# A change to a kernel

A Trainium2 kernel in Tile. Each change is traced through the code before it is run; then its result is given, and at the end why.

## The inputs

From the reference program:

~~~python
D_MODEL = 1024
BATCH = 1
SEQ = 256
DEPTH = 2
HEAD_DIM = 64
Q_BLOCK = 128
ROPE_THETA = 10000.0
EPS = 1e-6
NSA_HEADS = 8
NSA_KV_GROUPS = 2
NSA_CMP_LEN = 32
NSA_CMP_STRIDE = 16
NSA_CMP_HIDDEN = 128
NSA_SEL_LEN = 64
NSA_SEL_TOPK = 16
NSA_WINDOW = 512
FORCE_SCORE = 1e9
NSA_WIDTH = NSA_HEADS * HEAD_DIM
NSA_KV_WIDTH = NSA_KV_GROUPS * HEAD_DIM
FOX_HEADS = 8
FOX_WIDTH = FOX_HEADS * HEAD_DIM
MEM_LEN = 256
MEM_HEADS = 4
MEM_HEAD_DIM = 128
MEM_WIDTH = MEM_HEADS * MEM_HEAD_DIM
N_BRANCH = 3
IN_SPLITS = (NSA_WIDTH, 6 * NSA_KV_WIDTH, 3 * NSA_HEADS, NSA_WIDTH,
             3 * FOX_WIDTH, FOX_HEADS, FOX_WIDTH,
             MEM_WIDTH, MEM_WIDTH,
             N_BRANCH * D_MODEL)
IN_WIDTH = sum(IN_SPLITS)
kernel_name = 'hybrid_nsa_fox_memory_block'
_drawn_inputs = setup_inputs
def setup_inputs(seed: int = 0) -> dict:
    key = jax.random.key(seed)
    ks = jax.random.split(key, 24)
    f32 = jnp.float32
    L = DEPTH
    def nrm(k, shape, scale):
        return jax.random.normal(k, shape, f32) * scale
    def gain(k, shape):
        return 1.0 + 0.05 * jax.random.normal(k, shape, f32)
    cmp_in = NSA_CMP_LEN * HEAD_DIM
    return {
        'x': nrm(ks[0], (BATCH, SEQ, D_MODEL), 1.0),
        'mem': nrm(ks[1], (BATCH, MEM_LEN, D_MODEL), 1.0),
        'norm_g': gain(ks[2], (L, D_MODEL)),
        'mem_norm_g': gain(ks[3], (L, D_MODEL)),
        'w_in': nrm(ks[4], (L, D_MODEL, IN_WIDTH), D_MODEL ** -0.5),
        'nsa_q_norm': gain(ks[5], (L, HEAD_DIM)),
        'nsa_k_norm': gain(ks[6], (L, 3, HEAD_DIM)),
        'cmp_pe_k': nrm(ks[7], (L, NSA_CMP_LEN, HEAD_DIM), 0.1),
        'cmp_w1_k': nrm(ks[8], (L, cmp_in, NSA_CMP_HIDDEN), cmp_in ** -0.5),
        'cmp_w2_k': nrm(ks[9], (L, NSA_CMP_HIDDEN, HEAD_DIM), NSA_CMP_HIDDEN ** -0.5),
        'cmp_pe_v': nrm(ks[10], (L, NSA_CMP_LEN, HEAD_DIM), 0.1),
        'cmp_w1_v': nrm(ks[11], (L, cmp_in, NSA_CMP_HIDDEN), cmp_in ** -0.5),
        'cmp_w2_v': nrm(ks[12], (L, NSA_CMP_HIDDEN, HEAD_DIM), NSA_CMP_HIDDEN ** -0.5),
        'fox_q_norm': gain(ks[13], (L, HEAD_DIM)),
        'fox_k_norm': gain(ks[14], (L, HEAD_DIM)),
        'fox_f_bias': jax.random.uniform(ks[15], (L, FOX_HEADS), f32, 1.0, 4.0),
        'mem_q_norm': gain(ks[16], (L, MEM_HEAD_DIM)),
        'mem_k_norm': gain(ks[17], (L, MEM_HEAD_DIM)),
        'w_mem_kv': nrm(ks[18], (L, D_MODEL, 2 * MEM_WIDTH), D_MODEL ** -0.5),
        'w_branch_a': nrm(ks[19], (L, NSA_WIDTH, D_MODEL), NSA_WIDTH ** -0.5),
        'w_branch_b': nrm(ks[20], (L, FOX_WIDTH, D_MODEL), FOX_WIDTH ** -0.5),
        'w_branch_m': nrm(ks[21], (L, MEM_WIDTH, D_MODEL), MEM_WIDTH ** -0.5),
        'w_out': nrm(ks[22], (L, D_MODEL, D_MODEL), D_MODEL ** -0.5),
    }
def setup_inputs(seed=0):
    import zlib
    import numpy as np
    out = dict(_drawn_inputs(seed))
    spreads = {}
    factors = {'norm_g': 3.022,
     'mem_norm_g': 8.0,
     'nsa_q_norm': 8.0,
     'nsa_k_norm': 8.0,
     'cmp_pe_k': 8.0,
     'cmp_pe_v': 4.378,
     'fox_q_norm': 8.0,
     'fox_k_norm': 8.0,
     'mem_q_norm': 8.0,
     'mem_k_norm': 8.0}
    for name, (base, spread) in spreads.items():
        noise = np.random.default_rng([zlib.crc32(name.encode()), seed]).standard_normal(out[name].shape)
        drawn = base * np.exp(spread * noise) if base else spread * noise
        out[name] = __import__('jax').numpy.asarray(drawn.astype(out[name].dtype))
    for name, factor in factors.items():
        out[name] = (out[name] * factor).astype(out[name].dtype)
    return out
~~~

## The kernel

This version passes the check below. Parts that the changes do not touch are left out, as marked.

~~~python
from contextlib import ExitStack
import numpy as np
import concourse.bass as bass
import concourse.tile as tile
from concourse import mybir
from concourse._compat import with_exitstack
F32 = mybir.dt.float32
F32R = mybir.dt.float32r
AF = mybir.ActivationFunctionType
ALU = mybir.AluOpType
AXX = mybir.AxisListType.X
D = 1024
T = 256
NT = 2
NEG = -1e30
EPS = 1e-6
C_Q, C_K1, C_K2, C_SA = 0, 512, 1024, 1304
C_FQ, C_FK, C_FV, C_F, C_SB = 1816, 2328, 2840, 3352, 3360
C_MQ, C_SM, C_MG = 3872, 4384, 4896
def shape_constants():
    half = 32
    inv = (10000.0 ** (-np.arange(half, dtype=np.float32) / np.float32(half))).astype(np.float32)
# ... lines 23 to 25 left out
    sin2 = np.concatenate([-sin, sin], 1).reshape(NT, 128, 64).transpose(1, 0, 2)
    ident = np.eye(128, dtype=np.float32)
    p = np.arange(128)
    ntri = -(p[:, None] <= p[None, :]).astype(np.float32)
# ... lines 30 to 35 left out
    cm = np.where(p[None, :] <= p[:, None], 0.0, NEG).astype(np.float32)
    parts = [ident, cos2, sin2, ntri, even, odd, cmask, bmask, cm]
    cst = np.concatenate([a.reshape(128, -1) for a in parts], 1).astype(np.float32)
    return np.ascontiguousarray(cst)
def bcast(ap, parts, offset, n):
    return bass.AP(tensor=ap.tensor, offset=ap.offset + offset, ap=[[0, parts], [1, n]])
@with_exitstack
def hybrid_kernel(ctx: ExitStack, tc, I, cst_d, out_d):
    nc = tc.nc
    sb = ctx.enter_context(tc.tile_pool(name="sb", bufs=1))
    ps = ctx.enter_context(tc.tile_pool(name="ps", bufs=1, space=bass.MemoryType.PSUM))
    def S(shape, tag, bufs=1, dt=F32):
        return sb.tile(shape, dt, tag=tag, name=tag, bufs=bufs)
    def bank(tag, bufs):
        return lambda: ps.tile([128, 512], F32, tag=tag, name=tag, bufs=bufs)
    pmm, pS, pT, pO = bank("mm", 4), bank("S", 1), bank("T", 2), bank("O", 1)
    def T2():
        return S([128, 520], "t2", bufs=5)
    def split_rows(w, c0, n):
        k = w.shape[0]
        return [[w[r:r + 256, c0:c0 + n]] for r in range(0, k, 256)]
    def stream():
        def mkv(l):
            return split_rows(I["w_mem_kv"][l], 0, 512) + split_rows(I["w_mem_kv"][l], 512, 512)
        out = mkv(0)
        for l in range(2):
            w = I["w_in"][l]
            out += split_rows(w, C_K1, 512)
            out += [a + b for a, b in zip(split_rows(w, C_K2, 280), split_rows(w, C_F, 8))]
            out += split_rows(w, C_Q, 512) + [a + ["grd"] for a in split_rows(w, C_SA, 512)]
            cw = [[I[f"cmp_w1_{nm}"][l][r:r + 1024, :]] for nm in ("k", "v") for r in (0, 1024)]
            for a, b in zip(split_rows(w, C_FK, 512), cw):
                out += [a, b]
            for c in (C_FQ, C_FV, C_MQ, C_SB, C_SM, C_MG, C_MG + 512):
                out += split_rows(w, c, 512)
            for i, nm in enumerate("abm"):
                if i:
                    out += split_rows(w, C_MG + i * D, 512) + split_rows(w, C_MG + i * D + 512, 512)
                for n in (0, 512):
                    wb = I[f"w_branch_{nm}"][l]
                    if i == 0:
                        out += [[wb[g * 256 + r:g * 256 + r + 128, n:n + 512] for g in range(2)] for r in (0, 128)]
                    else:
                        out += split_rows(wb, n, 512)
            o0, o1 = split_rows(I["w_out"][l], 0, 512), split_rows(I["w_out"][l], 512, 512)
            out += o0[:2] + o1[:2] + o0[2:] + o1[2:]
            if l == 0:
                out += mkv(1)
        return out
    W = stream()
    loaded, parts = [], []
    RAW, LEAD, WB = 3, 1, 2
    def load_w():
        if len(loaded) == len(W):
            return
        spec = [c for c in W[len(loaded)] if c != "grd"]
        raw = S([128, 1024], "wraw", bufs=RAW)
        if spec[0].shape[0] == 128:
            v, n = raw.rearrange("p (k f) -> p k f", k=2), 512
# ... lines 95 to 107 left out
    def split_w():
# ... lines 109 to 111 left out
        k = v.shape[1]
        wh = S([128, 1024], "whi", bufs=WB, dt=F32R).rearrange("p (k f) -> p k f", k=k)
        wl = S([128, 1024], "wlo", bufs=WB, dt=F32R).rearrange("p (k f) -> p k f", k=k)
        if "grd" in W[len(parts)]:
            for j in range(2):
# ... lines 117 to 126 left out
    def next_w():
        q = used[0]
        used[0] += 1
        while len(parts) < min(q + 1 + LEAD, len(W)):
            while len(loaded) < min(len(parts) + RAW, len(W)) and len(loaded) <= len(parts):
                load_w()
            split_w()
        return parts[q]
    clock = [0]
    conts, units, pipe = [], [], [None, None]
    def later(d, fn):
        conts.append((clock[0] + d, fn))
    def tick():
        clock[0] += 1
        t_, p_ = pipe
        pipe[1], pipe[0] = t_, None
        if t_:
            t_.transpose()
        if p_:
            p_.product()
        if units:
            u_ = units.pop(0)
            u_.scores()
            pipe[0] = u_
        due = [c for c in conts if c[0] <= clock[0]]
        conts[:] = [c for c in conts if c[0] > clock[0]]
        for _, fn in due:
            fn()
    done_ = set()
    def mark(k):
        done_.add(k)
    def need(k):
        for _ in range(60):
            if k in done_:
                return
            tick()
        raise AssertionError(k)
    def gemm_steps(act, pp, g, last, consume):
        hi, lo = act[:2]
        wh, wl, n = next_w()
        for t in range(NT):
            ts = slice(t * 128, (t + 1) * 128)
            o_ = pp[t][:, :n]
            for k in range(2):
                kg = g * 2 + k
                nc.tensor.matmul(o_, hi[:, kg, ts], wh[:, k, :n], start=(kg == 0), stop=False)
                nc.tensor.matmul(o_, lo[:, kg, ts], wh[:, k, :n], start=False, stop=False)
                nc.tensor.matmul(o_, hi[:, kg, ts], wl[:, k, :n], start=False, stop=last and k == 1)
            if last:
                consume(t, o_)
        tick()
    def gemm(act, kk, consume, between=None):
        pp = [pmm(), pmm()]
        for g in range(kk // 2):
            gemm_steps(act, pp, g, g == kk // 2 - 1, consume)
            if between:
                between(g)
    cst = S([128, cst_d.shape[1]], "cst")
    mrow0 = S([128, NT, D], "big")
    def gain_rows(ap, offset):
        h = [S([128, 512], tag, bufs=2) for tag in ("PTh", "PTl")]
        for i in range(2):
            nc.sync.dma_start(h[i], bcast(ap, 128, offset + i * 512, 512))
        return h
# ... lines 191 to 200 left out
    def take(n):
        off[0] += n
        return cst[:, off[0] - n:off[0]]
    ident = take(128)
# ... lines 205 to 216 left out
    def evac(dst, src):
        evq[0] += 1
        if evq[0] % 2:
            nc.scalar.activation(dst, src, AF.Copy)
        else:
            nc.vector.tensor_copy(dst, src)
    def b3(ap, nh, w):
        return ap[:, :, None].to_broadcast([ap.shape[0], nh, w])
    def heads(p, n):
        return p.rearrange("p (h d) -> p h d", h=n)
    def rstd_of(ss, width, tag, scale=1.0):
        n = ss.shape[1]
        r = S([128, n], tag, bufs=4)
        nc.gpsimd.tensor_scalar(r, ss, 1.0 / width, EPS, op0=ALU.mult, op1=ALU.add)
        nc.gpsimd.tensor_tensor(r, r, mhalf[:, 0:n], op=ALU.pow)
        if not isinstance(scale, float) or scale != 1.0:
            nc.gpsimd.tensor_scalar(r, r, scale, None, op0=ALU.mult)
        return r
    def ss_heads(src, nh, w, scale=1.0):
        sq = T2()[:, :nh * w]
        ss = S([128, 8], "ss", bufs=6)[:, :nh]
        nc.scalar.activation(sq, src, AF.Square, scale=scale)
        nc.vector.tensor_reduce(ss, heads(sq, nh), axis=AXX, op=ALU.add)
        return ss
    def split_evac(hi, lo, src, scale=1.0):
        nc.scalar.activation(hi, src, AF.Copy, scale=scale)
        if isinstance(scale, float) and scale == 1.0:
            nc.vector.tensor_tensor(lo, src, hi.bitcast(F32), op=ALU.subtract)
        else:
            nc.vector.scalar_tensor_tensor(lo, src, scale, hi.bitcast(F32), op0=ALU.mult, op1=ALU.subtract)
    def act_pair(kk, tag):
        return [S([128, kk * T], tag + hl, bufs=2, dt=F32R).rearrange("p (k t) -> p k t", k=kk) for hl in "hl"]
    def to_T(dst, src, t, k0, scale=1.0):
        hi, lo = dst[:2]
        q = pT()
        for k in range(4):
            nc.tensor.transpose(q[:, k * 128:(k + 1) * 128], src[:, k * 128:(k + 1) * 128], ident)
        ts = slice(t * 128, (t + 1) * 128)
        split_evac(hi[:, k0:k0 + 4, ts], lo[:, k0:k0 + 4, ts], q.rearrange("p (k t) -> p k t", k=4), scale)
    def rope(dst, src, nh, Ct, St):
        tmp = heads(T2()[:, :nh * 64], nh)
        nc.vector.tensor_tensor(dst, src, Ct, op=ALU.mult)
        nc.vector.tensor_tensor(tmp[:, :, 0:32], src[:, :, 32:64], St[:, :, 0:32], op=ALU.mult)
        nc.vector.tensor_tensor(tmp[:, :, 32:64], src[:, :, 0:32], St[:, :, 32:64], op=ALU.mult)
        nc.gpsimd.tensor_tensor(dst, dst, tmp, op=ALU.add)
    def tb(ap, nh):
        return ap[:, None, :].to_broadcast([128, nh, 64])
    def mem_load():
        mrow = S([128, NT, D], "big")
        gb = gain_rows(I["mem_norm_g"], D)
        nc.sync.dma_start(mrow, I["mem"][0].rearrange("(t p) d -> p t d", p=128))
        return mrow, gb
    def mem_norm(mrow, gb, spread):
        mT = act_pair(8, "aT")
        rm = []
        for t in range(NT):
            xn = S([128, D], "t4", bufs=2)
            for k0 in (0, 4):
                ks = slice(k0 * 128, k0 * 128 + 512)
                nc.vector.tensor_tensor(xn[:, ks], mrow[:, t, ks], gb[k0 // 4], op=ALU.mult)
                def f(xn=xn, t=t, k0=k0):
                    to_T(mT, xn[:, k0 * 128:k0 * 128 + 512], t, k0)
# ... lines 279 to 282 left out
        def stats():
            for t in range(NT):
                ss = S([128, 1], "ssx", bufs=4)
                for j in range(2):
                    s2 = S([128, 1], "ssx2", bufs=4)
                    nc.scalar.activation(T2()[:, :512], mrow[:, t, j * 512:(j + 1) * 512], AF.Square, accum_out=s2)
                    if j == 0:
                        s1 = s2
                nc.gpsimd.tensor_tensor(ss, s1, s2, op=ALU.add)
                rm.append(rstd_of(ss, D, "rm"))
            mark("mem")
        if spread:
            later(5, stats)
# ... lines 296 to 298 left out
    def mem_kv(l, mT, rm):
        KT = [S([128, 4, T], f"mK{i}", dt=F32R) for i in range(2)]
        V = [S([128, NT, 512], f"mV{i}", dt=F32R) for i in range(2)]
        def on_k(t, p):
            ss = ss_heads(p, 4, 128, scale=rm[t])
            r = rstd_of(ss, 128, "rmk", rm[t])
            def s1():
                kn = T2()[:, :512]
                nc.vector.tensor_tensor(heads(kn, 4), heads(p, 4), b3(r, 4, 128), op=ALU.mult)
                def s2():
                    q = pT()
                    for h in range(4):
                        nc.tensor.transpose(q[:, h * 128:(h + 1) * 128], kn[:, h * 128:(h + 1) * 128], ident)
                    ts = slice(t * 128, (t + 1) * 128)
                    split_evac(KT[0][:, :, ts], KT[1][:, :, ts], q.rearrange("p (h t) -> p h t", h=4))
                later(1 + t, s2)
            later(1, s1)
        def on_v(t, p):
            nc.scalar.activation(V[0][:, t], p, AF.Copy, scale=rm[t])
            nc.vector.scalar_tensor_tensor(V[1][:, t], p, rm[t], V[0][:, t].bitcast(F32), op0=ALU.mult, op1=ALU.subtract)
        gemm(mT, 8, on_k)
        gemm(mT, 8, on_v)
        return KT, V
    class Out:
        def __init__(self, n, done):
            self.left, self.done, self.O = n, done, None
        def add(self, cols, lhsT, rhs):
            first = self.O is None
            if first:
                self.O = pO()
            nc.tensor.matmul(self.O[0:lhsT.shape[1], cols], lhsT, rhs, start=first, stop=False, skip_group_check=True)
        def close(self):
            self.left -= 1
            if self.left == 0:
                self.done(self.O)
    class Unit:
        def __init__(self, score, groups, diag, gate, order, product):
            self.score, self.groups, self.diag, self.gate, self.order, self.prod = score, groups, diag, gate, order, product
        def scores(self):
            sp = pS()
            self.score(sp)
            if self.diag:
                v = self.diag(sp)
                nc.vector.tensor_tensor(v, v, cm[:, None, :].to_broadcast([128, v.shape[1], 128]), op=ALU.add)
            m = S([128, 4], "m", bufs=4)
            d = S([128, 4], "d", bufs=4)
            self.P = S([128, 512], "P", bufs=2)
            n = 0
            for o_, w, c in self.groups:
                nc.vector.tensor_reduce(m[:, n:n + c], heads(sp[:, o_:o_ + w * c], c), axis=AXX, op=ALU.max, negate=True)
                for i in range(c):
                    k = slice(o_ + i * w, o_ + (i + 1) * w)
                    nc.scalar.activation(self.P[:, k], sp[:, k], AF.Exp, bias=m[:, n:n + 1], accum_out=d[:, n:n + 1])
                    n += 1
            d = d[:, :n]
            nc.vector.reciprocal(d, d)
            if self.gate is not None:
                g = self.gate()
                dg = d if len(g.shape) == 2 else heads(d, g.shape[1])
                nc.vector.tensor_tensor(dg, dg, g, op=ALU.mult)
            n = 0
            for o_, w, c in self.groups:
                P3 = heads(self.P[:, o_:o_ + w * c], c)
                nc.gpsimd.tensor_tensor(P3, P3, b3(d[:, n:n + c], c, w), op=ALU.mult)
                n += c
        def transpose(self):
            q = pT()
            for i, b in enumerate(self.order):
                nc.tensor.transpose(q[:, i * 128:(i + 1) * 128], self.P[:, b * 128:(b + 1) * 128], ident)
            w = 128 * len(self.order)
            self.PT = [S([128, 512], tag, bufs=2, dt=F32R)[:, :w] for tag in ("PTh", "PTl")]
            split_evac(self.PT[0], self.PT[1], q[:, :w])
        def product(self):
            self.prod(*self.PT)
    def fold(dst, O, rows, cols=slice(0, 512)):
        tm = T2()[0:64, :cols.stop - cols.start]
        nc.scalar.activation(tm, O[64:128, cols], AF.Copy)
        nc.vector.tensor_tensor(dst[rows], O[0:64, cols], tm, op=ALU.add)
    kcT = [S([128, 2, 16], f"kcT{i}", dt=F32R) for i in range(2)]
    for z_ in kcT:
        nc.gpsimd.memset(z_.bitcast(F32), 0.0)
    mT, rm = mem_norm(mrow0, gb0, False)
    load_w()
    load_w()
    for t in range(NT):
        nc.sync.dma_start(x[t], I["x"][0, t * 128:(t + 1) * 128, :])
    nc.sync.dma_start(cst[:, 128:], cst_d[:, 128:])
    for l in range(2):
        sm = S([128, 264], "smallp")
        g4 = sm[:, 0:256].rearrange("p (a d) -> p a d", a=4)
        nc.sync.dma_start(sm[:, 0:64], bcast(I["nsa_q_norm"], 128, l * 64, 64))
        nc.sync.dma_start(sm[:, 64:256], bcast(I["nsa_k_norm"], 128, l * 192, 192))
        fbias = sm[:, 256:264]
        nc.sync.dma_start(fbias, bcast(I["fox_f_bias"], 128, l * 8, 8))
        gb = gain_rows(I["norm_g"], l * D)
        gcol = S([128, 4], "gcol")
        nc.gpsimd.memset(gcol, 1.0)
        col = lambda name: I[name][l:l + 1, :].rearrange("a p -> p a")
        nc.sync.dma_start(gcol[0:64, 0:1], col("fox_q_norm"))
        nc.sync.dma_start(gcol[0:64, 1:2], col("fox_k_norm"))
# ... lines 399 to 405 left out
        fg = S([128, 1], "fg")
        mg = S([128, 1], "mg")
        Ct = S([128, NT, 3, 64], "Ct")
        St = S([128, NT, 3, 64], "St")
        def tables():
            nc.gpsimd.memset(fg, 1.0)
            nc.gpsimd.tensor_tensor(fg[0:64], gcol[0:64, 0:1], gcol[0:64, 1:2], op=ALU.mult)
            nc.gpsimd.tensor_scalar(fg[0:64], fg[0:64], 0.125, None, op0=ALU.mult)
            nc.gpsimd.tensor_tensor(mg, gcol[:, 2:3], gcol[:, 3:4], op=ALU.mult)
            nc.gpsimd.tensor_scalar(mg, mg, 128.0 ** -0.5, None, op0=ALU.mult)
            for i, a in enumerate((0, 2, 3)):
                gv = g4[:, a, :]
                for t in range(NT):
                    nc.gpsimd.tensor_tensor(Ct[:, t, i, :], cos[:, t, :], gv, op=ALU.mult)
                    nc.gpsimd.tensor_tensor(St[:, t, i, 0:32], sin[:, t, 0:32], gv[:, 32:64], op=ALU.mult)
                    nc.gpsimd.tensor_tensor(St[:, t, i, 32:64], sin[:, t, 32:64], gv[:, 0:32], op=ALU.mult)
        later(2, tables)
        hT = act_pair(8, "aT")
        def norm_x():
            for t in range(NT):
                xn = S([128, D], "t4", bufs=2)
                ss = S([128, 1], "ssx", bufs=4)
                nc.scalar.activation(xn, x[t], AF.Square, accum_out=ss)
                r = rstd_of(ss, D, "rx")
                def f(t=t, xn=xn, r=r):
                    for k0 in (0, 4):
                        ks = slice(k0 * 128, k0 * 128 + 512)
                        nc.vector.scalar_tensor_tensor(xn[:, ks], x[t][:, ks], r, gb[k0 // 4],
                                                       op0=ALU.mult, op1=ALU.mult)
                        later(1 + k0 // 4 + t, lambda k0=k0: to_T(hT, xn[:, k0 * 128:k0 * 128 + 512], t, k0))
                later(1 + t, f)
            later(5, lambda: mark(("h", l)))
        later(1, norm_x)
        need("mem")
        mKT, mV = mem_kv(l, mT, rm)
        done_.discard("mem")
        need(("h", l))
        KH = S([128, 2, 2, T], "KH", dt=F32R)
        KL = S([128, 2, T], "KL", dt=F32R)
# ... lines 445 to 447 left out
        def rope_k(t, p, i):
            r = rstd_of(ss_heads(p, 2, 64), 64, "rk")
            kr = heads(T2()[:, :128], 2)
            rope(kr, heads(p, 2), 2, tb(Ct[:, t, i, :], 2), tb(St[:, t, i, :], 2))
            def s1():
                nc.vector.tensor_tensor(kr, kr, b3(r, 2, 64), op=ALU.mult)
                def s2():
                    q = pT()
                    nc.tensor.transpose(q[:, 0:128], kr.rearrange("p h d -> p (h d)"), ident)
                    ts = slice(t * 128, (t + 1) * 128)
                    for g in range(2):
                        gs, os_ = slice(g * 64, (g + 1) * 64), slice(64 - g * 64, 128 - g * 64)
                        nc.scalar.activation(KH[gs, g, i - 1, ts], q[gs, 0:128], AF.Copy)
                        nc.vector.tensor_copy(KH[os_, g, i - 1, ts], q[gs, 0:128])
                        nc.vector.tensor_tensor(KL[gs, i - 1, ts], q[gs, 0:128], KH[gs, g, i - 1, ts].bitcast(F32),
                                                op=ALU.subtract)
                later(1 + t, s2)
            later(1, s1)
        VN = S([128, 2, NT, 2, 128], "VN", dt=F32R)
        def put_v(t, p, br):
            hi, lo = VN[:, br, t, :, 0:64], VN[:, br, t, :, 64:128]
            nc.scalar.activation(hi, heads(p, 2), AF.Copy)
            nc.vector.tensor_tensor(lo, heads(p, 2), hi.bitcast(F32), op=ALU.subtract)
        def on_k1(t, p):
            nc.scalar.activation(kcr[:, t, 1], heads(p[:, 128:256], 2), AF.Copy)
            put_v(t, p[:, 384:512], 0)
            rope_k(t, p[:, 256:384], 1)
            rope(kcr[:, t, 0], heads(p[:, 0:128], 2), 2, tb(cos[:, t, :], 2), tb(sin[:, t, :], 2))
        def on_k2(t, p):
            put_v(t, p[:, 128:256], 1)
            nc.scalar.activation(gat[:, t], p[:, 256:280].rearrange("p (h c) -> p h c", c=3), AF.Tanh, scale=0.5)
            nc.vector.tensor_tensor(fz[:, t], p[:, 280:288], fbias, op=ALU.add)
            rope_k(t, p[:, 0:128], 2)
# ... lines 481 to 483 left out
        def compress_in(i):
# ... lines 485 to 490 left out
            L = T2()[:, :480].rearrange("p (c g n) -> p c g n", c=16, g=2)
# ... lines 492 to 496 left out
            L3 = L.rearrange("p c g n -> p c (g n)")
            def s1():
                nc.scalar.activation(Lhl[i][:, :, 0:30], L3, AF.Copy)
                nc.vector.tensor_tensor(Lhl[i][:, :, 30:60], L3, Lhl[i][:, :, 0:30].bitcast(F32), op=ALU.subtract)
# ... lines 501 to 505 left out
        def forget():
# ... lines 507 to 512 left out
            nc.scalar.activation(fe, fe, AF.Exp, scale=-1.0)
            def s1():
                nc.vector.tensor_scalar(fu, fe, 2.0, None, op0=ALU.add)
                nc.vector.reciprocal(fu, fu)
                nc.vector.tensor_tensor(fu, fu, fe, op=ALU.mult)
                nc.vector.tensor_tensor(fe, fu, fu, op=ALU.mult)
                nc.vector.tensor_scalar(fw, fe, 1.0 / 17, None, op0=ALU.mult)
                for k in (15, 13, 11, 9, 7, 5, 3):
                    nc.vector.scalar_tensor_tensor(fw, fw, 1.0 / k, fe, op0=ALU.add, op1=ALU.mult)
                nc.vector.scalar_tensor_tensor(fw, fw, 1.0, fu, op0=ALU.add, op1=ALU.mult)
                nc.vector.scalar_tensor_tensor(lf.rearrange("p t h -> p (t h)"), fw, -2.0, fm,
                                               op0=ALU.mult, op1=ALU.add)
            later(1, s1)
            def s2():
                cp = pT()
                nc.tensor.matmul(cp[:, 0:8], ntri, lf[:, 0, :], start=True, stop=True)
                nc.tensor.matmul(cp[:, 8:16], ntri, lf[:, 1, :], start=True, stop=False)
                nc.tensor.matmul(cp[:, 8:16], nones, lf[:, 0, :], start=False, stop=True)
                nc.vector.tensor_copy(ncs.rearrange("p t h -> p (t h)"), cp[:, 0:16])
            later(2, s2)
        later(1, forget)
        QA = S([128, 2, 4, T], "big", dt=F32R)
        def on_q(t, p):
            r = rstd_of(ss_heads(p, 8, 64), 64, "rq", scale=0.125)
            qr = heads(T2()[:, :512], 8)
            rope(qr, heads(p, 8), 8, tb(Ct[:, t, 0, :], 8), tb(St[:, t, 0, :], 8))
            def s1():
                qp = T2()[:, :512].rearrange("p (j g d) -> p j g d", j=4, g=2)
                for g in range(2):
                    nc.vector.tensor_tensor(qp[:, :, g, :], qr[:, g * 4:g * 4 + 4, :], b3(r[:, g * 4:g * 4 + 4], 4, 64),
                                            op=ALU.mult)
                def s2():
                    q = pT()
                    for j in range(4):
                        nc.tensor.transpose(q[:, j * 128:(j + 1) * 128], qp[:, j].rearrange("p g d -> p (g d)"), ident)
                    q = q.rearrange("p (j t) -> p j t", j=4)
                    ts = slice(t * 128, (t + 1) * 128)
                    for g in range(2):
                        gs, os_ = slice(g * 64, (g + 1) * 64), slice(64 - g * 64, 128 - g * 64)
                        nc.scalar.activation(QA[gs, g, :, ts], q[gs], AF.Copy)
                        nc.vector.tensor_tensor(QA[os_, g, :, ts], q[gs], QA[gs, g, :, ts].bitcast(F32),
                                                op=ALU.subtract)
                later(1 + t, s2)
            later(1, s1)
        gemm(hT, 8, on_q)
        def on_silu(dst):
            def f(_, p):
                th = T2()[:, :512]
                nc.scalar.activation(th, p, AF.Tanh, scale=0.5)
                nc.vector.scalar_tensor_tensor(dst(_), th, 1.0, p, op0=ALU.add, op1=ALU.mult)
            return f
        def silu_path_T():
            sg = S([128, 4, T], "sg", bufs=2)
            hi, lo = hT
            pp = [pmm(), pmm()]
            for q in range(4):
                wh, wl, _ = next_w()
                for j in range(4):
                    o_ = pp[j // 2][:, (j % 2) * 256:(j % 2 + 1) * 256]
                    for k in range(2):
                        kg = q * 2 + k
                        ch, cl = [w_[:, k, j * 128:(j + 1) * 128] for w_ in (wh, wl)]
                        nc.tensor.matmul(o_, ch, hi[:, kg, :], start=(kg == 0 and j % 2 == 0), stop=False,
                                         skip_group_check=True)
                        nc.tensor.matmul(o_, ch, lo[:, kg, :], start=False, stop=False, skip_group_check=True)
                        nc.tensor.matmul(o_, cl, hi[:, kg, :], start=False, stop=(kg == 7), skip_group_check=True)
                    if q == 3 and j % 2:
                        on_silu(lambda i: sg[:, 2 * i:2 * i + 2, :].rearrange("p j t -> p (j t)"))(j // 2, pp[j // 2])
                tick()
            return sg
        sgA = silu_path_T()
        Vc = S([128, 512], "Vc").rearrange("p (r g d) -> p r g d", r=4, g=2)
        def compress_out(i, hp):
            ch = S([60, 128], "cmph", bufs=2)
            nc.scalar.activation(ch, hp[0:60, 0:128], AF.Copy)
            def s1():
                q = pT()
                nc.tensor.transpose(q[:, 0:60], ch, ident[0:60, 0:60])
                hs = S([128, 30], "cmphs", bufs=2)
                nc.vector.tensor_reduce(hs, q[:, 0:60].rearrange("p (a n) -> p n a", a=2), axis=AXX, op=ALU.add)
                th = S([128, 30], "cmpth", bufs=2)
                nc.scalar.activation(th, hs, AF.Tanh, scale=0.5)
                def s2():
                    if i == 0:
                        sT = S([128, 30], "sT")
                        nc.vector.scalar_tensor_tensor(sT, th, 1.0, hs, op0=ALU.add, op1=ALU.mult)
                        later(1, lambda: key(sT))
                    else:
                        sT = S([128, 4, 2, 16], "sTv")
                        nc.gpsimd.memset(sT, 0.0)
                        nc.vector.scalar_tensor_tensor(hs, th, 1.0, hs, op0=ALU.add, op1=ALU.mult)
                        nc.vector.tensor_copy(sT[:, :, :, 0:15], heads(hs, 2)[:, None].to_broadcast([128, 4, 2, 15]))
                        later(1, lambda: value(sT))
                later(1, s2)
            def key(sT):
                kp = pT()
                nc.tensor.matmul(kp[0:30, 0:64], sT, w2[:, 0, :], start=True, stop=True)
                kk = S([30, 64], "ckk")
# ... lines 611 to 615 left out
                def s4():
# ... lines 617 to 619 left out
                    def s5():
                        q2 = pT()
                        nc.tensor.transpose(q2[:, 0:30], kn.rearrange("p g d -> p (g d)"), ident[0:30, 0:30])
                        nc.scalar.activation(kcT[0][:, :, 0:15], heads(q2[:, 0:30], 2), AF.Copy)
                        for g in range(2):
                            gs = slice(g * 64, (g + 1) * 64)
                            nc.vector.tensor_tensor(kcT[1][gs, g, 0:15], q2[gs, g * 15:g * 15 + 15],
                                                    kcT[0][gs, g, 0:15].bitcast(F32), op=ALU.subtract)
                    later(1, s5)
                later(1, s4)
            def value(sT):
                vp = pT()
                nc.tensor.matmul(vp[:, 0:64], sT.rearrange("p r g n -> p (r g n)"), w2[:, 1, :], start=True, stop=True)
                nc.vector.tensor_tensor(Vc.rearrange("p r g d -> p (r g) d"), vp[:, 0:64][:, None, :].to_broadcast([128, 8, 64]), b3(bmask, 8, 64),
                                        op=ALU.mult)
            later(1, s1)
        cbox = []
        def compress_step(j):
# ... lines 638 to 650 left out
        class Cmp:
            def __init__(self, t, done):
                self.t, self.done = t, done
            def scores(self):
                t = self.t
                sp = pS()[:, 0:128].rearrange("p (h n) -> p h n", n=16)
                ts = slice(t * 128, (t + 1) * 128)
                for g in range(2):
                    for r in range(4):
                        nc.tensor.matmul(sp[:, 2 * r + g, :], QA[:, g, r, ts], kcT[0][:, g, :], start=True, stop=False)
                        nc.tensor.matmul(sp[:, 2 * r + g, :], QA[:, g, r, ts], kcT[1][:, g, :], start=False, stop=True)
                sm_ = S([128, 8, 15], "csm")
                nc.vector.tensor_tensor(sm_, sp[:, :, 0:15], cmask[:, t, None, :].to_broadcast([128, 8, 15]), op=ALU.add)
                m = S([128, 8], "cm")
                nc.vector.tensor_reduce(m, sm_, axis=AXX, op=ALU.max)
                nc.vector.tensor_scalar(m, m, -1e29, None, op0=ALU.max)
                nc.vector.tensor_tensor(sm_, sm_, b3(m, 8, 15), op=ALU.subtract)
                self.e = S([128, 8, 16], "ce")
                nc.gpsimd.memset(self.e, 0.0)
                nc.scalar.activation(self.e[:, :, 0:15], sm_, AF.Exp)
                def norm():
                    e, d = self.e, S([128, 8], "cd")
                    nc.vector.tensor_reduce(d, e, axis=AXX, op=ALU.add)
                    nc.vector.tensor_scalar(d, d, 0.5, None, op0=ALU.max)
                    nc.vector.reciprocal(d, d)
                    nc.vector.tensor_tensor(heads(d, 4), heads(d, 4), gat[:, t, :, 0].rearrange("p (g r) -> p r g", g=2),
                                            op=ALU.mult)
                    nc.vector.tensor_tensor(e, e, b3(d, 8, 16), op=ALU.mult)
                norm()
            def transpose(self):
                q = pT()
                nc.tensor.transpose(q[:, 0:128], self.e.rearrange("p h n -> p (h n)"), ident)
                self.eT = S([128, 128], "eT")
                evac(self.eT, q[:, 0:128])
            def product(self):
                O = pO()
                for r in range(4):
                    nc.tensor.matmul(O[:, r * 128:(r + 1) * 128], Vc[:, r].rearrange("p g d -> p (g d)"), self.eT,
                                     start=True, stop=True)
                self.done(O)
        oa_ = act_pair(4, "oT")
        def nsa_units(t):
            ts = slice(t * 128, (t + 1) * 128)
            sw = S([128, 512], "o")
            def done_c(O):
                nc.vector.tensor_tensor(sw, sw, O, op=ALU.add)
                s3 = heads(sw, 4)
                nc.vector.scalar_tensor_tensor(s3, s3, 0.25, sgA[:, :, ts], op0=ALU.mult, op1=ALU.mult)
                split_evac(oa_[0][:, :, ts], oa_[1][:, :, ts], s3)
                mark(("oTa", l, t))
            res = []
            for g in range(2):
                gs = slice(g * 64, (g + 1) * 64)
                out = Out(2 if t == 0 else 4, lambda O, gs=gs: fold(sw, O, gs))
                for br in ((None,) if t == 0 else (0, 1)):
                    for r0 in (0, 2):
                        def score(sp, br=br, g=g, r0=r0, gs=gs):
                            if br is None:
                                kh, kl = KH[:, g, :, 0:128], KL[gs, :, 0:128]
                            else:
                                kh, kl = KH[:, g, br, :], KL[gs, br, :]
                            for j in range(2):
                                o_ = sp[:, j * 256:(j + 1) * 256]
                                nc.tensor.matmul(o_, QA[:, g, r0 + j, ts], kh, start=(j == 0), stop=False,
                                                 skip_group_check=True)
                                nc.tensor.matmul(o_, QA[gs, g, r0 + j, ts], kl, start=False, stop=(j == 1),
                                                 skip_group_check=True)
                        def product(ph, pl, br=br, g=g, r0=r0, out=out):
                            cols = slice(r0 * 128, (r0 + 2) * 128)
                            for b in range(2):
                                v = VN[:, b, 0, g] if br is None else VN[:, br, b, g]
                                out.add(cols, v, ph[:, b * 256:(b + 1) * 256])
                                out.add(cols, v[:, 0:64], pl[:, b * 256:(b + 1) * 256])
                            out.close()
                        h0 = g * 4 + r0
                        if br is None:
                            args = ([(0, 128, 4)], lambda sp: heads(sp, 4), lambda h0=h0: gat[:, t, h0:h0 + 2, 1:3])
                        else:
                            args = ([(0, 256, 2)], lambda sp: heads(sp, 2)[:, :, 128:256],
                                    lambda h0=h0, br=br: gat[:, t, h0:h0 + 2, 1 + br])
                        res.append(Unit(score, *args, (0, 2, 1, 3), product))
            res.append(Cmp(t, done_c))
            return res
        fqT, fkT = S([65, 8, T], "fqT"), S([65, 8, T], "fkT")
        fV = S([128, NT, 8, 128], "fV", dt=F32R)
        def on_fv(t, p):
            nc.scalar.activation(fV[:, t, :, 0:64], heads(p, 8), AF.Copy)
            nc.vector.tensor_tensor(fV[:, t, :, 64:128], heads(p, 8), fV[:, t, :, 0:64].bitcast(F32), op=ALU.subtract)
        def on_fqk(dst, is_q):
            def f(t, p):
                r = rstd_of(ss_heads(p, 8, 64), 64, "rf")
                def s1():
                    z = heads(T2(), 8)
                    nc.vector.tensor_tensor(z[:, :, 0:64], heads(p, 8), b3(r, 8, 64), op=ALU.mult)
                    if is_q:
                        nc.gpsimd.memset(z[:, :, 64:65], 1.0)
                    else:
                        nc.gpsimd.tensor_copy(z[:, :, 64], ncs[:, t, :])
                    def s2(h0):
                        q = pT()
                        for h in range(4):
                            nc.tensor.transpose(q[0:65, h * 128:(h + 1) * 128], z[:, h0 + h, :], ident)
                        d = dst[:, h0:h0 + 4, t * 128:(t + 1) * 128]
                        s = q[0:65].rearrange("p (h t) -> p h t", h=4)
                        if is_q:
                            nc.scalar.activation(d, s, AF.Copy, scale=fg[0:65])
                        else:
                            evac(d, s)
                    later(1 + t, lambda: s2(0))
                    later(2 + t, lambda: s2(4))
                later(1, s1)
            return f
        gemm(hT, 8, on_fqk(fkT, False), between=compress_step)
        for t in range(NT):
            units.extend(nsa_units(t))
        gemm(hT, 8, on_fqk(fqT, True))
        gemm(hT, 8, on_fv)
        def merge_gate():
            th = [S([128, NT, 512], "t4", bufs=2) for n in range(2)]
            for n in range(2):
                gemm(hT, 8, lambda t, p: nc.scalar.activation(th[n][:, t], p, AF.Tanh, scale=0.5))
            return th
        u = S([128, NT, D], "big")
        uT = None
        def branch(i, act, th, key):
            need(("oT" + key, l, 0))
            need(("oT" + key, l, 1))
            for n in range(2):
                def f(t, p, n=n):
                    uv, tn = u[:, t, n * 512:(n + 1) * 512], th[n][:, t]
                    if i == 0:
                        nc.vector.scalar_tensor_tensor(uv, tn, 1.0, p, op0=ALU.add, op1=ALU.mult)
                    else:
                        nc.vector.scalar_tensor_tensor(tn, tn, 1.0, p, op0=ALU.add, op1=ALU.mult)
                        nc.gpsimd.tensor_tensor(uv, uv, tn, op=ALU.add)
                    if i == 2:
                        later(2 if n == 0 else 1, lambda: to_T(uT, uv, t, n * 4, 0.5))
                gemm(act, 4, f)
        mq = [S([128, 4, T], f"mq{i}", dt=F32R) for i in range(2)]
        def on_mq(t, p):
            r = rstd_of(ss_heads(p, 4, 128), 128, "rmk")
            def s1():
                z = T2()[:, :512]
                nc.vector.tensor_tensor(heads(z, 4), heads(p, 4), b3(r, 4, 128), op=ALU.mult)
                def s2():
                    q = pT()
                    for h in range(4):
                        nc.tensor.transpose(q[:, h * 128:(h + 1) * 128], z[:, h * 128:(h + 1) * 128], ident)
                    ts = slice(t * 128, (t + 1) * 128)
                    split_evac(mq[0][:, :, ts], mq[1][:, :, ts], q.rearrange("p (h t) -> p h t", h=4), mg)
                later(1 + t, s2)
            later(1, s1)
        gemm(hT, 8, on_mq)
        sgB = silu_path_T()
        ob_ = act_pair(4, "oT")
        def fox_units():
            res = []
            for h0 in range(0, 8, 2):
                def done(O, h0=h0):
                    pr = T2()[:, :256]
                    for j in range(2):
                        fold(pr, O, slice(j * 64, (j + 1) * 64), slice(j * 256, (j + 1) * 256))
                    nc.vector.scalar_tensor_tensor(pr, pr, 0.5, sgB[:, h0 // 2, :], op0=ALU.mult, op1=ALU.mult)
                    split_evac(ob_[0][:, h0 // 2, :], ob_[1][:, h0 // 2, :], pr)
                    if h0 == 6:
                        mark(("oTb", l, 0))
                        mark(("oTb", l, 1))
                out = Out(2, done)
                for h in (h0, h0 + 1):
                    def score(sp, h=h):
                        nc.tensor.matmul(sp[:, 0:128], fqT[:, h, 0:128], fkT[:, h, 0:128], start=True, stop=False,
                                         skip_group_check=True)
                        nc.tensor.matmul(sp[:, 128:384], fqT[:, h, 128:256], fkT[:, h, :], start=False, stop=True,
                                         skip_group_check=True)
                    def product(ph, pl, h=h, out=out):
                        c = (h % 2) * 256
                        for kb in range(2):
                            cols, ks = slice(c + kb * 128, c + 256), slice(kb * 256, 256 + kb * 128)
                            out.add(cols, fV[:, kb, h, :], ph[:, ks])
                            out.add(cols, fV[:, kb, h, 0:64], pl[:, ks])
                        out.close()
                    res.append(Unit(score, [(0, 128, 1), (128, 256, 1)],
                                    lambda sp: sp.rearrange("p (a b) -> p a b", b=256)[:, :, 0:128],
                                    None, (0, 1, 2), product))
            return res
        units.extend(fox_units())
        sgM = silu_path_T()
        om_ = act_pair(4, "oT")
        def mem_units():
            res = []
            for h0 in (0, 2):
                def done(O, h0=h0):
                    pr = T2()[:, :512]
                    nc.vector.scalar_tensor_tensor(heads(pr, 2), heads(O, 2), 0.5, sgM[:, h0:h0 + 2, :],
                                                   op0=ALU.mult, op1=ALU.mult)
                    split_evac(om_[0][:, h0:h0 + 2, :], om_[1][:, h0:h0 + 2, :], heads(pr, 2))
                    mark(("oTm", l, h0 // 2))
                out = Out(2, done)
                for j in range(2):
                    h = h0 + j
                    def score(bank_, h=h):
                        for t in range(NT):
                            ts = slice(t * 128, (t + 1) * 128)
                            o_ = bank_[:, t * 256:(t + 1) * 256]
                            for i_, (a, b) in enumerate(((0, 0), (1, 0), (0, 1))):
                                nc.tensor.matmul(o_, mq[a][:, h, ts], mKT[b][:, h, :], start=(t == 0 and i_ == 0),
                                                 stop=(i_ == 2), skip_group_check=True)
                    def product(ph, pl, h=h, j=j, out=out):
                        cols = slice(j * 256, (j + 1) * 256)
                        for b in range(2):
                            vh, vl = [v[:, b, h * 128:(h + 1) * 128] for v in mV]
                            bs = slice(b * 256, (b + 1) * 256)
                            out.add(cols, vh, ph[:, bs])
                            out.add(cols, vh, pl[:, bs])
                            out.add(cols, vl, ph[:, bs])
                        out.close()
                    res.append(Unit(score, [(0, 256, 2)], None, None, (0, 2, 1, 3), product))
            return res
        units.extend(mem_units())
        th = merge_gate()
        branch(0, oa_, th, "a")
        th = merge_gate()
        branch(1, ob_, th, "b")
        th = merge_gate()
        uT = act_pair(8, "aT")
        branch(2, om_, th, "m")
        pp = [[pmm() for t in range(NT)] for n in range(2)]
        def on_out(n):
            def f(t, p):
                ns = slice(n * 512, (n + 1) * 512)
                nc.vector.tensor_tensor(x[t][:, ns], p, x[t][:, ns], op=ALU.add)
                if l == 1:
                    nc.sync.dma_start(out_d[0, t * 128:(t + 1) * 128, ns], x[t][:, ns])
            return f
        for n, g in ((0, 0), (0, 1), (1, 0), (1, 1), (0, 2), (0, 3), (1, 2), (1, 3)):
            gemm_steps(uT, pp[n], g, g == 3, on_out(n))
            if l == 0 and (n, g) == (1, 1):
                mrow, gbm = mem_load()
                box = []
                later(1, lambda: box.append(mem_norm(mrow, gbm, True)))
        if l == 0:
            mT, rm = box[0]
    while conts or units or pipe[0] or pipe[1]:
        tick()
_INS = ['x', 'mem', 'norm_g', 'mem_norm_g', 'w_in', 'nsa_q_norm', 'nsa_k_norm',
        'cmp_pe_k', 'cmp_w1_k', 'cmp_w2_k', 'cmp_pe_v', 'cmp_w1_v', 'cmp_w2_v',
        'fox_q_norm', 'fox_k_norm', 'fox_f_bias', 'mem_q_norm', 'mem_k_norm', 'w_mem_kv',
        'w_branch_a', 'w_branch_b', 'w_branch_m', 'w_out']
def kernel(**inputs):
# ... lines 900 to 905 left out
    for name, a in named:
        arrays[f"in_{name}_dram"] = a
        aps[name] = nc.dram_tensor(f"in_{name}_dram", a.shape, mybir.dt.from_np(a.dtype), kind="ExternalInput").ap()
    out = nc.dram_tensor("out_0_dram", (1, T, D), F32, kind="ExternalOutput").ap()
# ... lines 910 to 914 left out
~~~

## The check

Each version is built for the chip and then run in the instruction-level simulator with its race detector on. The run must end, and the outputs must be finite and agree with the reference within bounds. A version can fail by a data race, a semaphore race, a deadlock, NaN or inf, wrong values, a read of memory that it has not written, or a refusal by the build. The simulator fills memory that was never written with NaN and refuses most reads of bytes that still belong to an earlier tile. Tile gives a tile its slot at its first write; tiles of one tag take their slots in the order in which the code first writes them, while other ready work may be reordered; a deadlock over slots is found when the kernel is built. The race detector takes semaphore waits and drains, with what follows from them, as order. Queue order serves between TensorE's matmuls and transposes, except in the row-tile case below; on another engine it does not order a compute instruction's write after an earlier compute instruction's read, whatever the distance. It also counts as data races, when nothing orders them, two engines on one PSUM bank and 32-partition quadrant, reads included; two matmuls from different row tiles of one tiling mode into one bank and quadrant; and two Pool instructions in which different Q7 cores both read or both write the same 16 partitions, the cores being counted from each operand's start partition. A wait on an engine's compute instruction covers its earlier compute instructions. Most reads of SBUF or PSUM bytes last written under another tensor's name are refused, padding included.

## Change 1, to the kernel above

~~~diff
--- before.py
+++ after.py
@@ -66,7 +66,7 @@
             cw = [[I[f"cmp_w1_{nm}"][l][r:r + 1024, :]] for nm in ("k", "v") for r in (0, 1024)]
             for a, b in zip(split_rows(w, C_FK, 512), cw):
                 out += [a, b]
-            for c in (C_FQ, C_FV, C_MQ, C_SB, C_SM, C_MG, C_MG + 512):
+            for c in (C_FQ, C_FV, C_SB, C_SM, C_MG, C_MG + 512, C_MQ):
                 out += split_rows(w, c, 512)
             for i, nm in enumerate("abm"):
                 if i:
@@ -371,7 +371,7 @@
         def product(self):
             self.prod(*self.PT)
     def fold(dst, O, rows, cols=slice(0, 512)):
-        tm = T2()[0:64, :cols.stop - cols.start]
+        tm = S([128, 512], "tm", bufs=2)[0:64, :cols.stop - cols.start]
         nc.scalar.activation(tm, O[64:128, cols], AF.Copy)
         nc.vector.tensor_tensor(dst[rows], O[0:64, cols], tm, op=ALU.add)
     kcT = [S([128, 2, 16], f"kcT{i}", dt=F32R) for i in range(2)]
@@ -691,7 +691,7 @@
         oa_ = act_pair(4, "oT")
         def nsa_units(t):
             ts = slice(t * 128, (t + 1) * 128)
-            sw = S([128, 512], "o")
+            sw = S([128, 512], "o", bufs=2)
             def done_c(O):
                 nc.vector.tensor_tensor(sw, sw, O, op=ALU.add)
                 s3 = heads(sw, 4)
@@ -731,7 +731,7 @@
                         res.append(Unit(score, *args, (0, 2, 1, 3), product))
             res.append(Cmp(t, done_c))
             return res
-        fqT, fkT = S([65, 8, T], "fqT"), S([65, 8, T], "fkT")
+        fqT, fkT = [S([128, 8, T], n)[0:65] for n in ("fqT", "fkT")]
         fV = S([128, NT, 8, 128], "fV", dt=F32R)
         def on_fv(t, p):
             nc.scalar.activation(fV[:, t, :, 0:64], heads(p, 8), AF.Copy)
@@ -786,28 +786,13 @@
                     if i == 2:
                         later(2 if n == 0 else 1, lambda: to_T(uT, uv, t, n * 4, 0.5))
                 gemm(act, 4, f)
-        mq = [S([128, 4, T], f"mq{i}", dt=F32R) for i in range(2)]
-        def on_mq(t, p):
-            r = rstd_of(ss_heads(p, 4, 128), 128, "rmk")
-            def s1():
-                z = T2()[:, :512]
-                nc.vector.tensor_tensor(heads(z, 4), heads(p, 4), b3(r, 4, 128), op=ALU.mult)
-                def s2():
-                    q = pT()
-                    for h in range(4):
-                        nc.tensor.transpose(q[:, h * 128:(h + 1) * 128], z[:, h * 128:(h + 1) * 128], ident)
-                    ts = slice(t * 128, (t + 1) * 128)
-                    split_evac(mq[0][:, :, ts], mq[1][:, :, ts], q.rearrange("p (h t) -> p h t", h=4), mg)
-                later(1 + t, s2)
-            later(1, s1)
-        gemm(hT, 8, on_mq)
         sgB = silu_path_T()
         ob_ = act_pair(4, "oT")
         def fox_units():
             res = []
             for h0 in range(0, 8, 2):
                 def done(O, h0=h0):
-                    pr = T2()[:, :256]
+                    pr = S([128, 256], "pr")
                     for j in range(2):
                         fold(pr, O, slice(j * 64, (j + 1) * 64), slice(j * 256, (j + 1) * 256))
                     nc.vector.scalar_tensor_tensor(pr, pr, 0.5, sgB[:, h0 // 2, :], op0=ALU.mult, op1=ALU.mult)
@@ -835,6 +820,26 @@
             return res
         units.extend(fox_units())
         sgM = silu_path_T()
+        th = merge_gate()
+        while units:
+            tick()
+        mq_ = S([128, 2, 4, T], "fqT", dt=F32R)
+        mq = [mq_[:, i] for i in range(2)]
+        def on_mq(t, p):
+            r = rstd_of(ss_heads(p, 4, 128), 128, "rmk")
+            def s1():
+                z = T2()[:, :512]
+                nc.vector.tensor_tensor(heads(z, 4), heads(p, 4), b3(r, 4, 128), op=ALU.mult)
+                def s2():
+                    q = pT()
+                    for h in range(4):
+                        nc.tensor.transpose(q[:, h * 128:(h + 1) * 128], z[:, h * 128:(h + 1) * 128], ident)
+                    ts = slice(t * 128, (t + 1) * 128)
+                    split_evac(mq[0][:, :, ts], mq[1][:, :, ts], q.rearrange("p (h t) -> p h t", h=4), mg)
+                    mark(("mq", l, t))
+                later(1 + t, s2)
+            later(1, s1)
+        gemm(hT, 8, on_mq)
         om_ = act_pair(4, "oT")
         def mem_units():
             res = []
@@ -866,8 +871,9 @@
                         out.close()
                     res.append(Unit(score, [(0, 256, 2)], None, None, (0, 2, 1, 3), product))
             return res
+        need(("mq", l, 0))
+        need(("mq", l, 1))
         units.extend(mem_units())
-        th = merge_gate()
         branch(0, oa_, th, "a")
         th = merge_gate()
         branch(1, ob_, th, "b")
~~~

### Trace

**1. The diff, hunk by hunk.**
- `stream()`: the four C_MQ pieces move behind C_MG + 512.
- `fold`: `tm` leaves tag "t2" for tag "tm", 2 slots of 2 KiB.
- `sw`: tag "o" grows from 1 to 2 slots.
- `fqT`, `fkT`: allocated [128, 8, 256], sliced `[0:65]`.
- The mq block leaves its place before `sgB`; tags "mq0" and "mq1" vanish.
- Fox `done`: `pr` gets tag "pr", 1 KiB.
- After `sgM`: `merge_gate()`, `while units: tick()`, `mq_` under tag "fqT" (F32R), the mq gemm, and a new mark `("mq", l, t)`.
- Before `units.extend(mem_units())`: two `need` calls. The old `merge_gate()` after it is removed.

**2. Weight order.** `next_w` hands out `parts[q]` by position. The calls after the FK gemm are now FQ, FV, silu B, silu M, two merge-gate gemms, mq, then the branch a pieces. The stream reads C_FQ, C_FV, C_SB, C_SM, C_MG, C_MG + 512, C_MQ, followed by `w_branch_a` because `if i:` adds nothing for i = 0. Each run has four pieces, so position and use agree.

**3. Space.** tm adds 4 KiB, "o" 2 KiB and pr 1 KiB. The mq pair gave back 2 × 4·256·4 = 8 KiB. `mq_` is 2·4·256·4 = 8 KiB, exactly the fqT slot, and a 65-row tile already reserved its bytes on all partitions. The net is about −1 KiB, so no sum is needed.

**4. Tick count, since the removed gemm took four ticks.** The NSA queue holds 5 units for t = 0 (four Unit, one Cmp) and 9 for t = 1, that is 14. Unit k has scores at tick k, transpose at k+1 and product at k+2. FQ takes ticks 1–4, FV 5–8, silu B 9–12. Fox units 15–22 are appended with NSA units 13 and 14 still queued. Silu M takes 13–16 and merge_gate 17–24. Cmp(1) is unit 14, so `done_c` for t = 1 comes in tick 16.

**5. Does tag "sg" (`bufs=2`) now deadlock?** sgA, sgB and sgM share two slots, so sgM needs sgA's. Its first write, `on_silu(...)` at q == 3, is written before tick 16, while `done_c` reads `sgA[:, :, ts]` inside tick 16. The write comes before the old tile's last read in code order, a real inversion that the removed gemm used to prevent. Whether it is a cycle depends on what `done_c` needs.

The blocked STTs hold two "t2" slots (their `th`) and two "mm" banks. Cmp(1)'s product needs `Vc`, `eT` (written at tick 15), and the one "O" bank, which unit 13's fold releases at tick 15. `done_c` then writes `sw` and `oa_`. Neither touches "mm", "t2" or sgM; `fold` now uses "tm". Tick 16 also transposes unit 15, which takes "T" and PTh/PTl slots, all with earlier owners.

Other ready work may be scheduled past a write that lacks a slot, so `done_c` can go first and free sgA. The dependency graph has no cycle. The cost is a stall.

**6. Does work after the stall lean on it in a circle?** merge_gate takes the other two mm banks; its second gemm merely waits until two banks are free. Its `th` tiles use "t4", whose earlier owners (`xn`) were last read by the transposes before `need(("h", l))` was met. Fox products need sgB, written by tick 12. None precedes `done_c` as a requirement.

**7. Reuse of fqT's slot.** `fqT` is read in fox `score`, last by unit 22 at tick 22. merge_gate ends at 24, so `while units` finds nothing left and guards the order anyway. The mq gemm runs in ticks 25–28; `on_mq` fires before tick 28, `s1` runs in that tick, and `s2` writes `mq_` in ticks 29 and 30. All fqT reads are therefore written earlier, and Tile releases the slot after them with its own semaphores.

In layer 1 the new fqT is written long after the mem scores, because branch m has waited on `("oTm", l, ·)`.

**8. Bytes read under the name `mq_`.** `score` reads `mq[a][:, h, ts]` for a = 0, 1. `split_evac(mq[0][:, :, ts], mq[1][:, :, ts], ...)` writes all 128 partitions, four heads and both t. The `need` calls put both writes before the mem units. fqT is read on 65 partitions; `s2(0)` and `s2(4)` write 65 rows of eight heads for both t, so the unused rows 65–127 are never read.

**9. `need` and marks.** `mark(("mq", l, t))` sits in `s2`; two further ticks meet both keys, far below 60. The oTa key for t = 1 is marked at tick 16, and oTb by the fox flush at tick 24, both before their branches.

**10. Tag "oT", two slots.** om_ takes oa_'s slot. Mem units are appended just before branch a, whose four gemm steps occupy the next four ticks. Mem unit 2 has its product in the fourth tick, after the last matmul reading `oa_`, so the first om_ write follows in code order too.

**11. fold, pr and sw.** tm is written on `[0:64, :w]` and read on the same range. ACT reads O at partition 64 and VectorE reads O at 0, ordered through tm. VectorE's one PSUM input is O, which the Trainium skill's PSUM page allows. pr's two halves, rows 0–63 and 64–127, are both written before the STT reads it. A second "o" slot only loosens waiting.

**12. Other lifetimes.** `u` takes QA's "big" slot in branch a; the last QA read is Cmp(1) at tick 14. hT is still live for the mq gemm, since uT takes the other "aT" slot. compress_in, split_w and load_w are partly left out; the printed `stream` passes them pieces of unchanged shape.

**13. Weighing.** The riskiest new access is sgM's first write ahead of `done_c`'s read of sgA. It closes because `nc.vector.scalar_tensor_tensor(s3, s3, 0.25, sgA[:, :, ts], ...)` depends on nothing that waits for sgM. Slot deadlock at that tag is the remaining risk. The forecast is a pass.

Verdict before the run: it passes the check (chance of passing: 84 in 100).

### Result

The version passed the check.

## Why change 1 passed

A near version read memory that it had not written, or went out of bounds:

~~~text
RuntimeError: Attempt to read data for sbuf tensor fqT_2598 (id: 460) accessed memory that's potentially conflicting with
  - fqT_1029 (line 48, id: 193)
~~~

From that version to this one:

~~~diff
--- before.py
+++ after.py
@@ -837,4 +837,5 @@
                     ts = slice(t * 128, (t + 1) * 128)
                     split_evac(mq[0][:, :, ts], mq[1][:, :, ts], q.rearrange("p (h t) -> p h t", h=4), mg)
+                    mark(("mq", l, t))
                 later(1 + t, s2)
             later(1, s1)
@@ -871,4 +872,6 @@
                     res.append(Unit(score, [(0, 256, 2)], None, None, (0, 2, 1, 3), product))
             return res
+        need(("mq", l, 0))
+        need(("mq", l, 1))
         units.extend(mem_units())
         branch(0, oa_, th, "a")
~~~

The riskiest place is the new `mq_`, allocated as `S([128, 2, 4, T], "fqT", dt=F32R)`, so it shares its one slot with fox's `fqT`. The mq gemm fills ticks 25–28, counting from the FQ gemm. In tick 28 `s1` runs and queues `s2` with `later(1 + t, s2)`, due in ticks 29 and 30.

Inside `tick`, `u_.scores()` runs before the due continuations. Without the two `need` lines, the mem units would be appended after tick 28, and the first `score` would read `mq[a][:, h, ts]` for both t in tick 29, ahead of either `split_evac`. That is the near version, and its message fits: a read through `fqT_2598` touches bytes that may still be those of `fqT_1029`. Likely these are `mq_` and the old `fqT`; the message gives names but not the reading instruction.

Here `mark(("mq", l, t))` follows each `split_evac`, and the two `need` calls run ticks 29 and 30 before `units.extend(mem_units())`. Scores start in tick 31, after both halves are written. The deciding rules are the check's, that bytes still belonging to an earlier tile may not be read, and the code's order inside `tick`. Tile derives its waits from the accesses as written; it does not move a read behind a write that the code issues later.

The trace in hindsight. Steps 7 to 9 decide it: `s2` in ticks 29 and 30, then "The `need` calls put both writes before the mem units"; the recount gives the same ticks. Step 13 ranks the sgM write as riskiest, but the near run failed at the `mq_` read, which step 8 had closed.

The result settles step 5's doubt: the build found no slot deadlock at tag "sg", where sgM's first write precedes `done_c` in tick 16. Step 5 rested on the stated freedom to schedule other ready work first. Step 12 passed over left-out parts of compress_in, split_w and load_w. The simulator pass settles nothing about the chip.

To carry over. When a buffer filled by delayed continuations moves close to its consumer, count the tick of each write and of the first read, including the order inside one tick. Check that a wait such as `need` covers the last write before the consumer is queued.
